# A change to a kernel

A Trainium2 kernel in raw Bass. Each change is traced through the code before it is run; then its result is given, and at the end why.

## The inputs

From the reference program:

~~~python
D_MODEL = 1024
BATCH = 1
SEQ = 512
DEPTH = 2
N_MIXERS = 2
PLE_DIM = 256
ATT_HEADS = 16
ATT_HEAD_DIM = 64
ATT_WIDTH = ATT_HEADS * ATT_HEAD_DIM
QUERY_BLOCK = 128
REC_HEADS = 8
REC_KEY_DIM = 128
REC_VAL_DIM = 128
REC_WIDTH = REC_HEADS * REC_KEY_DIM
REC_VWIDTH = REC_HEADS * REC_VAL_DIM
CHUNK = 64
N_ATT_LAYERS = (DEPTH + 1) // 2
N_REC_LAYERS = DEPTH // 2
EPS = 1e-6
DEPTH_2 = 1
GRID_W = 64
F32 = jnp.float32
HY_WIDTH = D_MODEL // 4
NA_HEAD_DIM = 64
NA_WIDTH = D_MODEL // 2
NA_HEADS = NA_WIDTH // NA_HEAD_DIM
POOL_WIDTH = D_MODEL // 4
POOL_WINDOWS = (2, 4, 8, 16)
POOL_GROUPS = len(POOL_WINDOWS)
POOL_GROUP_DIM = POOL_WIDTH // POOL_GROUPS
IN_WIDTH = 3 * HY_WIDTH + 3 * NA_WIDTH + POOL_WIDTH
SHORT_CONV = 3
FILTER_EMB = 33
FILTER_BANDS = (FILTER_EMB - 1) // 2
FILTER_HIDDEN = 64
DECAY_FAST = 0.3
DECAY_SLOW = 1.5
DECAY_TARGET = 1e-2
NA_KH_MAX = 8
NA_KW = 16
N_EXPERTS = 16
EC_CAPACITY = 2
EXPERT_FF = 2 * D_MODEL
_drawn_inputs = setup_inputs
def setup_inputs(seed=0):
    out = dict(first_inputs(seed))
    for name, value in second_inputs(seed + 1).items():
        if name != "x":
            out[name + "_2"] = value
    return out
def setup_inputs(seed=0):
    import zlib
    import numpy as np
    out = dict(_drawn_inputs(seed))
    spreads = {}
    factors = {'norm1_g_2': 3.758,
     'hy_short_b_2': 5.734,
     'hy_f_b1_2': 7.269,
     'hy_f_b2_2': 6.978,
     'hy_f_freq_2': 8.0,
     'na_rpb_2': 8.0,
     'mix_norm_g_2': 5.281,
     'norm2_g_2': 6.831,
     'final_g_2': 2.952}
    for name, (base, spread) in spreads.items():
        noise = np.random.default_rng([zlib.crc32(name.encode()), seed]).standard_normal(out[name].shape)
        drawn = base * np.exp(spread * noise) if base else spread * noise
        out[name] = __import__('jax').numpy.asarray(drawn.astype(out[name].dtype))
    for name, factor in factors.items():
        out[name] = (out[name] * factor).astype(out[name].dtype)
    return out
~~~

## The kernel

This version passes the check below. Parts that the changes do not touch are left out, as marked.

~~~python
from contextlib import ExitStack
import numpy as np
import concourse.bass as bass
from concourse import mybir
F32 = mybir.dt.float32
I32 = mybir.dt.int32
ALU = mybir.AluOpType
ACT = mybir.ActivationFunctionType
AX = mybir.AxisListType.X
P = 128
T = 512
TT = T // P
D = 1024
KT = D // P
EPS = 1e-6
AH, AD = 16, 64
RH = 8
LEVELS = 7
NH = 8
GW = 64
RPB_ROWS, RPB_COLS = 15, 31
NE = 16
CAP = 64
FF = 2048
PAIRS = NE // 2
WRING = 8
MOE_BANKS = 4
NEG = -1.0e30
# ... lines 29 to 46 left out
    slot = (np.arange(P) % CAP + 1).astype(np.float32)[:, None]
# ... lines 48 to 50 left out
        half = 1 << level
# ... lines 52 to 63 left out
    inverse = np.stack([np.cos(angle), np.sin(angle)]) / T
# ... lines 65 to 69 left out
    decay = np.exp(-lin[:, None] * deltas[None, :])
    decay = np.concatenate([decay, decay], axis=1)[token]
# ... lines 72 to 89 left out
    def bank(self, name):
        return self.banks[self.index[name] % len(self.banks)]
    def nth(self, name):
        return self.index[name] + 1
    def drained(self, name):
        return self.drain_sem[self.reader[name]], self.rank[name]
# ... lines 96 to 112 left out
def before_state(h):
    return [("q1", h + 2)] if h + 2 < RH else [("g1", 3 if h == RH - 2 else 5)]
def after_output(h):
# ... lines 116 to 122 stand in the diff
        yield (*name, 0), first
        yield (*name, 1), second
# ... lines 125 to 140 left out
    def tail(layer, middle=()):
# ... lines 142 to 147 left out
        out, gate = list(row_joint("out", layer, 4)), list(row_joint("gate", layer, 2))
# ... lines 149 to 164 left out
        for i in range(2):
            yield from pre(layer + 1, i)
            yield from ple(2 + i)
# ... lines 168 to 175 stand in the diff
        if i + 1 < TT:
# ... lines 177 to 180 left out
        for part in "abcd":
# ... lines 182 to 222 left out
    def scores(m):
        for b in range(2):
            for h in (2 * m, 2 * m + 1):
                yield ("s2", h, b), "dve"
# ... lines 227 to 238 stand in the diff
        for part in range(2):
# ... lines 240 to 243 left out
        for part in range(2):
            yield ("Z", j, part), "dve"
# ... lines 246 to 253 stand in the diff
            for n in range(2):
# ... lines 255 to 285 left out
        for half in range(2):
# ... lines 287 to 313 left out
    for half in range(2):
        yield ("y", NE - 1, half), "act"
        yield from added(PAIRS - 1, (half,))
def two_blocks(nc, a, out):
    ctx = ExitStack()
    with ctx:
        def sb(name, cols, dt=F32, rows=P):
            return ctx.enter_context(nc.sbuf_tensor(name, [rows, cols], dt))
        def sem(name):
            return ctx.enter_context(nc.semaphore(name))
        arena = sb("arena", 49152)
        def cut(off, *dims, rows=P):
            n = int(np.prod(dims))
            v = arena[0:rows, off:off + n]
            if len(dims) == 2:
                return v.rearrange("p (a b) -> p a b", a=dims[0])
            if len(dims) == 3:
                return v.rearrange("p (a b c) -> p a b c", a=dims[0], b=dims[1])
            return v
        H = cut(0, TT, D)
        UT0, UT = cut(28672, KT, T), cut(12288, KT, T)
        tri = [0, 128, 384, 768]
        v0 = cut(32768, TT, D)
# ... lines 337 to 358 left out
        i1 = cut(28672, TT, D)
# ... lines 360 to 369 left out
        zc, fwout = cut(39936, T, rows=33), cut(40448, T, rows=64)
        sine_x, sine_r, sine_1, sine_2 = [cut(off, T, rows=64) for off in (40960, 41472, 41984, 39936)]
# ... lines 372 to 377 stand in the diff
        odd_sum = [cut(31760 + 256 * n, 256) for n in range(2)]
        zrow, tmp2 = cut(40960, TT, 256), cut(41984, TT, 256)
        tmpA, tmpB = cut(41984, T), cut(42496, T)
        praw, psum_t, pdiff, invc = cut(43008, 2, T), cut(44032, T + 16), cut(44560, 2, T), cut(45584, 2, T)
        bias2 = [43008, 43008 + 640]
        strip_at, strip_w, strip_key, strip_bias = (0, 192, 448, 704), (192, 256, 256, 192), (0, 64, 192, 320), (256, 0, 0, 448)
# ... lines 384 to 404 left out
        cols = sb("cols", 93)
# ... lines 406 to 438 left out
        filled, by_act, by_dve = sem("filled"), sem("drained_act"), sem("drained_dve")
        led = Ledger(list(psum_jobs()), banks, by_act, by_dve)
        nth, drained = led.nth, led.drained
# ... lines 442 to 446 left out
# ... lines 447 to 460 stand in the diff
        joint_loaded = {}
        for s in range(4):
            for n, (tag, c0) in enumerate((("q0", 0), ("k0", D), ("g0", 3 * D))):
                if s < 2:
                    joint_loaded[tag, s] = sem(f"joint_{tag}_{s}")
# ... lines 466 to 469 left out
        half_slabs(("out", 0), a["att_w_out"], (12288, 16384), (("g0", 2, "d"), ("q0", 3, "d")))
        half_slabs(("gate", 0), a["ple_w_gate"][0], (36864, 20480), (("k0", 3, "d"), ("g0s", 7)))
# ... lines 472 to 479 stand in the diff
        rec_slab("g1", 0, 6144, ("i1", 7, 1))
# ... lines 481 to 485 left out
# ... lines 486 to 511 stand in the diff
# ... lines 512 to 514 left out
        def row_weights(tag, layer):
# ... lines 516 to 524 stand in the diff
            return [cut(slabs[(tag, j, half)][3], KT, P) for half in range(2)]
# ... lines 526 to 558 left out
        z_ready, prod_ready = sem("z_ready"), sem("product_ready")
        pool_ready, fsum = sem("pool_ready"), sem("filter_sums")
        fw_summed, bias_ready = sem("filter_weights_summed"), sem("bias_ready")
        edges_zeroed = sem("edges_zeroed")
        na_squared, hy_squared, pool_squared = sem("na_squared"), sem("hy_squared"), sem("pool_squared")
# ... lines 564 to 569 stand in the diff
# ... lines 570 to 572 left out
        def _(sp):
            def load_x(i):
                sp.dma_start(H[:, i, :], a["x"][P * i:P * i + P, :]).then_inc(x_loaded[i], 16)
            load_x(0)
            for name, (src, kt, n, at, after, loaded) in slabs.items():
                if isinstance(after, int):
                    sp.wait_ge(h_done, after)
                elif after is not None:
                    sp.wait_ge(filled, nth(after))
                if name == ("bias",):
                    sp.wait_ge(scratch_written, 32 * NH)
                    for group in range(16):
                        half, r = divmod(group, 8)
                        rows = bass.AP(a["bias_rows"].tensor, 8 * 32 * RPB_ROWS * half + 32 * r,
# ... lines 587 to 609 left out
            def slab_free(n):
                kind, e, r = EXPERT_SLABS[n]
                if n < LOOSE:
                    sp.wait_ge(w_read, n + 5)
                elif kind == "up" and r < 6:
                    sp.wait_ge(w_read, FREED_EARLY[kind, e, r | 1] + 8)
                elif kind == "up":
                    sp.wait_ge(ff_filled, 4 * e + 4)
                elif r < 3:
                    sp.wait_ge(w_read, FREED_EARLY[kind, e, r] + 8)
                else:
# ... lines 621 to 627 stand in the diff
                    sp.wait_ge(hy_squared, 2)
                elif n == 3:
                    sp.wait_ge(filled, nth(("o2", NH // 2 - 1)))
                elif n == 4:
                    sp.wait_ge(filled, nth(("out2", 3, 1, 1)))
                elif n == 7:
                    gate_row, up_row = [first_rows(tag, LOOSE) for tag in ("w_gate_2", "w_up_2")]
                    sp.dma_start(loose[0], gate_row).then_inc(last_loaded[0], 16)
                    for half in range(2):
                        sp.dma_start(loose[1 + half], up_row[:, 1024 * half:1024 * half + 1024]).then_inc(last_loaded[0], 16)
# ... lines 638 to 657 left out
            for i in range(TT):
                if i < 2:
                    sp.wait_ge(final_in, i + 1)
                else:
                    sp.wait_ge(last_scaled, i - 1)
                sp.dma_start(out[P * i:P * i + P, :], rows_out[:, i, :]).then_inc(out_written, 16)
            sp.wait_ge(out_written, 16 * TT)
        @block.gpsimd
        def _(pool):
            roots = [0]
            def tile_root(c):
                roots[0] += 1
# ... lines 670 to 677 stand in the diff
# ... lines 678 to 683 left out
            pool.dma_start(w_small, w_cols(wa, 4 * D, AH)).then_inc(forget_loaded, 16)
# ... lines 685 to 769 left out
            for h in range(RH):
# ... lines 771 to 778 left out
                if h == RH - 3:
                    pool.wait_ge(f_act, 2 * RH)
# ... lines 781 to 794 stand in the diff
                    pool.wait_ge(*drained(("s2", h - 2, 1)))
                raw = raw2[:, h, :].rearrange("p (r s c) -> p s r c", r=8, s=4)[:, ::-1, ::-1, ::-1]
                for at, first, n, w0 in ((0, 0, 4, 0), (256, 1, 3, 32), (448, 0, 3, 56)):
                    dst = cut(bias2[h % 2] + at, 64 * n).rearrange("p (s r c) -> p s r c", s=n, r=8)
                    win = window[:, w0:w0 + 8 * n].rearrange("p (s c) -> p s c", s=n)
                    pool.tensor_tensor(dst, raw[:, first:first + n], win[:, :, None, :].broadcast_to([P, n, 8, 8]), ALU.add
                                       ).then_inc(bias_ready, 1)
# ... lines 802 to 819 stand in the diff
# ... lines 820 to 834 left out
        def _(pe):
            def job_bank(name):
                if led.reused(name):
                    pe.wait_ge(*led.freed(name))
                return led.bank(name)
# ... lines 840 to 849 left out
            def channel_major(tag, m, w, c, xT):
                bank = job_bank((tag, m))
                for k in range(KT):
                    mm = pe.matmul(bank[:, :], w[:, k, c:c + P], xT[:, k, :], start=(k == 0), stop=(k == KT - 1))
                mm.then_inc(filled, 1)
# ... lines 855 to 862 left out
            def projection_cm(tag, slabs_, groups, xT):
                for m in range(groups):
                    if m % 4 == 0:
                        w = need_slab(pe, (tag, m // 4))
                    channel_major(tag, m, w, P * (m % 4), xT)
# ... lines 868 to 874 left out
            def row_product(name, x, w):
                bank = job_bank(name)
# ... lines 877 to 882 stand in the diff
                    lo, hi = row_weights(tag, layer)
                    t2, t4 = row_t2[layer], row_t4[layer]
# ... lines 885 to 947 left out
                if layer == 0:
                    follow()
# ... lines 950 to 959 stand in the diff
# ... lines 960 to 968 left out
            for k in range(KT):
                at = 64 * (k % 2)
                mm = pe.matmul(bank[at:at + AH, :], w_small[:, k, :], UT0[:, k, :], start=(k < 2), stop=(k >= KT - 2))
            mm.then_inc(filled, 1)
            def joint_projection(tag, j):
                n = JOINTS.index((tag, j))
                s1, s2, s4 = w_sums[n % 2]
# ... lines 976 to 1051 left out
                row_product(("i1", 1, 1), tile_1r[:, 0:4, :], wlo[:, 0:4, :])
                row_product(("i1", 2, 0), UT[:, 4:8, 0:P], wlo[:, 4:8, :])
                row_product(("i1", 2, 1), tile_1r[:, 4:8, :], wlo[:, 4:8, :])
# ... lines 1055 to 1059 left out
                row_product(("i1", 4, 1), tile_3r, t4)
# ... lines 1061 to 1136 left out
            def spectrum(tag, j, part, src):
                w = need_slab(pe, ("dft", part))
                bank = job_bank((tag, j, part))
                for odd in range(2):
                    for n in range(2):
# ... lines 1142 to 1168 stand in the diff
                        w, key = strip_w[strip], strip_key[strip]
# ... lines 1170 to 1175 left out
            def pair_transposes(m):
                for n in range(2):
                    h = 2 * m + n
                    pe.wait_ge(probs_scaled, AH + h + 1)
                    strips = [cut(prob2[n] + strip_at[s], strip_w[s]) for s in range(4)]
# ... lines 1181 to 1189 left out
            def pair_values2(m):
# ... lines 1191 to 1196 left out
                for step, (tile, at, q, w) in enumerate(((3, 768, 0, 128), (1, 256, 128, 256), (3, 896, 384, 128),
                                                         (0, 0, 0, 256), (2, 512, 256, 256))):
                    for n in range(2):
                        c = AD * (2 * m + n)
# ... lines 1201 to 1208 stand in the diff
                for k in range(KT):
# ... lines 1210 to 1230 left out
                    spectrum("Z", j, part, lambda i, part: zrow[:, i, :])
# ... lines 1232 to 1239 stand in the diff
                    for n in range(2):
                        bank = job_bank(("pooled", n))
                        pe.matmul(bank[:, :], poolw[:, P * n:P * n + P], pdiff[:, n, :], start=True, stop=True).then_inc(filled, 1)
                    pe.wait_ge(prod_ready, 1)
                    for n in range(2):
                        bank = job_bank(("conv", n))
                        inverse = [need_slab(pe, ("inverse", part)) for part in range(2)]
# ... lines 1247 to 1465 left out
        def _(act):
# ... lines 1467 to 1485 left out
            def copy(dst, name, src=None, scale=1.0, func=ACT.Identity):
                act.wait_ge(filled, nth(name))
                bank = led.bank(name)
                act.activation(dst, bank[:, :] if src is None else src(bank), func, scale=scale).then_inc(by_act, 1)
            def strip_major(x):
                return x.rearrange("p (s r c) -> p s r c", s=8, r=8)
            def token_order(x):
                return x.rearrange("p (r s c) -> p s r c", r=8, s=8)
# ... lines 1494 to 1638 left out
            for h in range(RH):
# ... lines 1640 to 1655 left out
                for tag, j in after_output(h):
                    if tag == "g1":
                        late_gate(j)
# ... lines 1659 to 1676 stand in the diff
# ... lines 1677 to 1681 left out
            for m in range(1, NH // 2 + 1):
# ... lines 1683 to 1689 stand in the diff
                        act.activation(sq_pool[:, n, :], led.bank(("pooled", n))[:, :], ACT.Square, scale=pscale[:, n:n + 1]
# ... lines 1691 to 1693 left out
                if m == NH // 2:
                    for n in range(2):
                        act.wait_ge(yh_ready, n + 1)
                        act.activation(mixT2[:, n, :], hy[:, n, 0:T], ACT.Identity, scale=gain_mix[:, n:n + 1]).then_inc(mix_scaled, 1)
                        act.activation(sq_hy[:, n, :], hy[:, n, 0:T], ACT.Square).then_inc(hy_squared, 1)
# ... lines 1699 to 1756 left out
        def _(dve):
            steps = [0]
            def step(ins):
                steps[0] += 1
                ins.then_inc(dve_step, 1)
                dve.wait_ge(dve_step, steps[0])
# ... lines 1763 to 1798 left out
            def copy(dst, name, src=None):
                dve.wait_ge(filled, nth(name))
                bank = led.bank(name)
                dve.tensor_copy(dst, bank[:, :] if src is None else src(bank)).then_inc(by_dve, 1)
# ... lines 1803 to 1822 left out
                def put(slot, c, part, more):
                    return dve.tensor_tensor(dst[slot][:, c], part, more, ALU.add)
# ... lines 1825 to 1863 left out
                    dve.tensor_tensor(i1[:, t, 0:512], led.bank(("i1", 2, t))[:, :], i1_first[t], ALU.add).then_inc(by_dve, 1)
            def i1_rows():
# ... lines 1866 to 1871 left out
                def part(x, t):
                    return x[:, :, P * t:P * t + P]
# ... lines 1874 to 1886 left out
                    return dve.tensor_tensor(dst, led.bank(("i1", p, t))[:, :], more, ALU.add)
                lo, hi = slice(0, 512), slice(512, 1024)
                first, second, fourth = i1_first, i1_second, i1_fourth
# ... lines 1890 to 1903 left out
            def row_weight(tag, layer, n):
# ... lines 1905 to 1914 stand in the diff
                    elif layer == 0:
                        dve.wait_ge(*drained(("k0", 3, "d")))
                    else:
                        dve.wait_ge(filled, nth(("g1", RH - 1)))
# ... lines 1919 to 1927 left out
                    ins = dve.tensor_tensor(t4 if tag == "gate" else lo[:, 4:8, :], lo[:, 4:8, :], t2, ALU.subtract)
                ins.then_inc(w_summed, 1)
            def input_weight(n):
                lo, hi = [cut(slabs[("i1", half)][3], KT, T) for half in range(2)]
# ... lines 1932 to 1938 stand in the diff
                    dve.wait_ge(*weights_summed("i1", 0, 1))
                    ins = dve.tensor_tensor(t2, hi[:, 4:8, :], t1, ALU.subtract)
                elif n == 4:
                    dve.wait_ge(filled, nth(("gate", 0, 7, 1)))
                    dve.wait_ge(*weights_summed("i1", 0, 2))
                    ins = dve.tensor_tensor(t4, lo[:, 4:8, :], t2, ALU.subtract)
# ... lines 1945 to 1950 stand in the diff
                    dve.wait_ge(filled, nth(name))
                    return dve.tensor_tensor(dst, led.bank(name)[:, :], more, ALU.add)
                def token_sums(tag, x, ns):
                    a11, a12, a21, a22 = x[:, 0:4, 0:256], x[:, 4:8, 0:256], x[:, 0:4, 256:512], x[:, 4:8, 256:512]
# ... lines 1955 to 2025 left out
                        dve.tensor_tensor(g[:, c], led.bank(("ple", layer, i, half))[:, :], g[:, c], ALU.mult).then_inc(by_dve, 1)
# ... lines 2027 to 2029 left out
                def rows(i):
                    if i >= 2:
                        dve.wait_ge(filled, nth(("u", layer + 1, i - 2, 1)))
                    pre(layer + 1, i, u_rows[i % 2])
# ... lines 2034 to 2097 left out
                if layer == 0:
                    input_weight(2)
# ... lines 2100 to 2106 stand in the diff
                for half in range(2):
# ... lines 2108 to 2254 left out
                dve.tensor_tensor(onorm, led.bank(("o1", h))[:, :].rearrange("p (c t) -> p c t", c=TT),
                                  r[:, :, None].broadcast_to([P, TT, P]), ALU.mult).then_inc(by_dve, 1)
# ... lines 2257 to 2285 left out
            def sum_filter_weights():
                wa, wb, d = fwout[:, 0:256], fwout[:, 256:512], sine_r[:, 0:256]
                dve.wait_ge(zc_loaded, 32)
                step(dve.tensor_tensor(d, wa, wb, ALU.subtract))
# ... lines 2290 to 2296 stand in the diff
                dve.wait_ge(*drained(("fh3", TT - 1)))
                first, second = fh[0:1, 0, 0:256], fh[0:1, 0, 256:512]
                step(dve.tensor_tensor(first, first, second, ALU.add))
                step(dve.tensor_scalar(first, first, 0.5, None, ALU.mult))
                dve.tensor_copy(second, first).then_inc(fsum, 1)
# ... lines 2302 to 2335 left out
            tail(1, UT, gain_u[2], [drained(("t1", RH - 1)), (head_gated, RH - 3)], filter_rows, True)
            def taps(m, dst, tmp):
# ... lines 2338 to 2344 stand in the diff
                dve.tensor_tensor(hy[:, 2 + m, 0:T], tmpA, tmpB, ALU.mult).then_inc(z_ready, 1)
# ... lines 2346 to 2353 stand in the diff
                m, r0 = g // 2, 64 * (g % 2)
# ... lines 2355 to 2363 left out
            def strip_major(x):
# ... lines 2365 to 2372 stand in the diff
                    for n in range(2):
                        dve.wait_ge(filled, nth(("pt2", 2 * m - 2 + n, 1)))
                for b in range(2):
                    for n in range(2):
                        h = 2 * m + n
                        dve.wait_ge(bias_ready, 3 * h + 3)
                        dve.wait_ge(filled, nth(("s2", h, b)))
# ... lines 2380 to 2386 stand in the diff
                dve.wait_ge(probs_in, 4 * AH + 8 * m)
                for n in range(2):
                    dve.tensor_scalar(nmx[:, 4 * n:4 * n + 4], mx[:, 4 * n:4 * n + 4], -1.0, None, ALU.mult).then_inc(scores_in, 1)
            def unfolded(n, dst):
                tag, j, part = SPECTRA[n]
                even, odd, c = led.bank(SPECTRA[n])[:, 0:256], odd_sum[n % 2], slice(256 * part, 256 * part + 256)
                dve.wait_ge(first_copied, len(JOINTS) + n + 1)
# ... lines 2394 to 2400 stand in the diff
                unfolded(n, fh)
            strip_scores(0)
            dve.wait_ge(*drained(SPECTRA[-1]))
# ... lines 2404 to 2414 left out
            dve.tensor_tensor(tmp2[:, upper, :], hi[:, lower, :], hi[:, upper, :], ALU.add).then_inc(prod_ready, 1)
            for m in range(1, NH // 2 + 1):
                for n in range(2):
# ... lines 2418 to 2421 left out
                        ins = dve.tensor_scalar(pr, pr, rinv[:, s:s + 1], None, ALU.mult)
# ... lines 2423 to 2429 stand in the diff
                        dve.tensor_scalar(mixT2[:, 6 + n, :], led.bank(("pooled", n))[:, :], pscale[:, n:n + 1],
# ... lines 2431 to 2462 left out
                    ins = dve.scalar_tensor_tensor(H[:, i, c], led.bank(("out2", i, half, g))[:, :], rstd[:, 3 * i + g:3 * i + g + 1],
                                                   H[:, i, c], ALU.mult, ALU.add)
# ... lines 2465 to 2531 left out
                dve.tensor_tensor(H[:, i, c], H[:, i, c], moe.bank(("add", q, i, half))[:, :], ALU.add).then_inc(moe_dve, 1)
# ... lines 2533 to 2587 left out
def kernel(**inputs):
# ... lines 2589 to 2617 left out
    a["bias_rows"] = nc.dram_tensor("bias_rows", (NH, 2, 8, 32 * RPB_ROWS), F32, kind="Internal").ap()
# ... lines 2619 to 2622 left out
~~~

## The check

Each version is built for the chip and then run in the instruction-level simulator with its race detector on. The run must end, and the outputs must be finite and agree with the reference within bounds. A version can fail by a data race, a semaphore race, a deadlock, NaN or inf, wrong values, a read of memory that it has not written, or a refusal by the build. The simulator fills memory that was never written with NaN and refuses most reads of bytes that still belong to an earlier tile.

## Change 1, to the kernel above

~~~diff
--- before.py
+++ after.py
@@ -116,7 +116,8 @@
     if h + 3 < RH:
         return [("f1", h + 3)]
     return {RH - 3: [("g1", 2)], RH - 2: [("g1", 4)], RH - 1: [("g1", 6), ("g1", 7)]}[h]
-EARLY_COLUMNS = [("hy", 4), ("hy", 5), ("pool", 0), ("pool", 1)]
+COLUMNS = [("hy", 4), ("pool", 0), ("hy", 0), ("hy", 2)] + [("qk", m) for m in range(NH // 2)]
+EARLY = 4
 SPECTRA = [(tag, j, part) for tag in ("H", "Z") for j in range(2) for part in range(2)]
 def psum_jobs():
     def rows(name, first, second):
@@ -168,8 +169,12 @@
         if layer == 0:
             yield from row_ending()
             return
+        yield ("cols", 0, "e"), "act"
         yield from pre(layer + 1, 2)
+        yield ("cols", 1, "e"), "act"
         yield from pre(layer + 1, 3)
+        yield ("cols", 2, "e"), "act"
+        yield ("cols", 3, "e"), "act"
     yield from pre(0, 0)
     for i in range(TT):
         yield ("v0", i, 0), "act"
@@ -227,12 +232,13 @@
     def out2(i, half):
         for g in (0, 2, 1):
             yield ("out2", i, half, g), "dve"
-    for tag, m in EARLY_COLUMNS:
-        yield (tag, m), "act"
-    for m in range(4):
-        yield ("hy", m), "act"
-    yield ("q2", 0), "act"
-    yield ("k2", 0), "dve"
+    def columns(n):
+        if n >= EARLY:
+            yield ("cols", n, "e"), "act"
+        for part in "bcd":
+            yield ("cols", n, part), "dve"
+    for n in range(EARLY + 1):
+        yield from columns(n)
     for i in range(TT):
         yield ("v2", i), "act"
     for j in range(2):
@@ -246,8 +252,7 @@
     yield from scores(0)
     for m in range(1, NH // 2 + 1):
         if m < NH // 2:
-            yield ("q2", m), "act"
-            yield ("k2", m), "dve"
+            yield from columns(EARLY + m)
         else:
             for n in range(2):
                 yield ("pooled", n), "dve"
@@ -372,6 +377,12 @@
         decay, hs, fh = cut(32768, TT, T), cut(34816, TT, T), cut(47104, TT, T)
         hy = cut(28672, 6, T + 2)
         v2 = cut(32768, TT, T)
+        cols_t = [cut(4096 + 1024 * n, 4, 256) for n in range(4)]
+        cols_s = [[cut(at, 4, P) for at in ats] for ats in
+                  ((34816, 35328, 35840), (38912, 39424, 39936), (10240, 10752, 11264), (8192, 8704, 11776))]
+        cols_set = (0, 1, 0, 1, 0, 2, 3, 2)
+        cols_first = [cut(at, 2, 256) for at in (36864, 37376, 37888, 38400, 37888, 35584, 36096, 35584)]
+        cols_u = [[cut(at, 256) for at in ((36352, 36608, 32272) if n <= EARLY else (34816, 35072, 35328))] for n in range(8)]
         q2 = [cut(36864 + 1024 * n, T) for n in range(2)]
         k2 = [cut(37376 + 1024 * n, T) for n in range(2)]
         raw2 = cut(38912, NH, 256)
@@ -447,14 +458,22 @@
         h_mixed, h_done = sem("h_mixed"), sem("h_done")
         misc = sem("misc_loaded")
         scaled = sem("rows_scaled")
-        slabs = {}
-        def slab(name, src, kt, n, at, after):
-            slabs[name] = (src, kt, n, at, after, sem("_".join(str(x) for x in ("loaded", *name))))
+        slabs, slab_turn = {}, {}
+        def slab(name, src, kt, n, at, after, follows=None):
+            if follows is None:
+                slabs[name] = (src, kt, n, at, after, sem("_".join(str(x) for x in ("loaded", *name))))
+                slab_turn[name] = 1
+            else:
+                slabs[name] = (src, kt, n, at, after, slabs[follows][-1])
+                slab_turn[name] = slab_turn[follows] + 1
+        def slab_landed(name):
+            return slabs[name][-1], 16 * slab_turn[name]
         def w_cols(w, c0, n):
             return w[:, c0:c0 + n].rearrange("(k p) n -> p k n", p=P)
-        def half_slabs(tag, w, places, after, c0=0):
+        def half_slabs(tag, w, places, after, c0=0, follows=None):
             for s in range(2):
-                slab((*tag, s), w_cols(w, c0 + 512 * s, 512), KT, 512, places[s], after[s])
+                slab((*tag, s), w_cols(w, c0 + 512 * s, 512), KT, 512, places[s], after[s],
+                     None if follows is None else (*follows, s))
         wa, wr, wi = a["att_w_in"], a["rec_w_in"], a["w_in_2"]
         p_cols = lambda layer: a["ple_w_proj"][layer].rearrange("(k p) n -> p k n", p=P)
         half_slabs(("v0",), wa, (4096, 8192), (None, None), 2 * D)
@@ -472,8 +491,8 @@
         slab(("ple", 0), p_cols(0), 2, D, 24576, ("o0", 7))
         def rec_slab(tag, pair, at, after):
             c0 = {"q1": 0, "f1": D, "g1": 3 * D}[tag] + 256 * pair
-            slab((tag, pair), w_cols(wr, c0, 256), KT, 256, at, after)
-        half_slabs(("i1",), wr, (4096, 8192), (("out", 0, 4, 1), ("gate", 0, 5, 1)), 2 * D)
+            slab((tag, pair), w_cols(wr, c0, 256), KT, 256, at, after, (tag, pair - 2) if pair >= 2 and (tag, pair) != ("g1", 3) else None)
+        half_slabs(("i1",), wr, (4096, 8192), (("out", 0, 4, 1), ("gate", 0, 5, 1)), 2 * D, ("v0",))
         rec_slab("f1", 0, 32768, TT)
         rec_slab("q1", 0, 34816, TT)
         rec_slab("f1", 1, 4096, ("i1", 7, 1))
@@ -486,26 +505,28 @@
         rec_slab("g1", 1, 34816, ("f1", 5))
         rec_slab("g1", 2, 4096, ("q1", 5))
         rec_slab("g1", 3, 6144, ("f1", 7))
-        half_slabs(("out", 1), a["rec_w_out"], (32768, 8192), (("g1", 3), ("o1", RH - 1)))
-        half_slabs(("gate", 1), a["ple_w_gate"][1], (20480, 24576), (("o1", RH - 1),) * 2)
-        slab(("ple", 1), p_cols(1), 2, D, 36864, ("o1", RH - 1))
+        half_slabs(("out", 1), a["rec_w_out"], (32768, 8192), (("g1", 3), ("o1", RH - 1)), 0, ("out", 0))
+        half_slabs(("gate", 1), a["ple_w_gate"][1], (20480, 24576), (("o1", RH - 1),) * 2, 0, ("gate", 0))
+        slab(("ple", 1), p_cols(1), 2, D, 36864, ("o1", RH - 1), ("ple", 0))
         rows_of = lambda x: x.rearrange("(k p) n -> p k n", p=P)
         slab(("decay",), rows_of(a["decay"]), TT, T, 32768, ("out", 1, 4, 1))
         for n in range(2):
             slab(("dft", n), rows_of(a["dft"][n]), TT, T // 2, 8192 + 1024 * n, ("out", 1, 4, 1))
-        slab(("hy", 1), w_cols(wi, 512, 256), KT, 256, 16384, ("out", 1, 4, 1))
+        slab(("hy", 4), w_cols(wi, 512, 256), KT, 256, 16384, ("out", 1, 4, 1))
         slab(("pool", 0), w_cols(wi, 2304, 256), KT, 256, 18432, ("out", 1, 4, 1))
+        slab(("hy", 0), w_cols(wi, 0, 256), KT, 256, 10240, ("out", 1, 4, 1))
+        slab(("hy", 2), w_cols(wi, 256, 256), KT, 256, 40960, ("fh3", TT - 1))
         slab(("q2", 0), w_cols(wi, 768, 256), KT, 256, 24576, ("gate", 1, 7, 1))
         slab(("k2", 0), w_cols(wi, 1280, 256), KT, 256, 26624, ("gate", 1, 7, 1))
         slab(("v2", 0), w_cols(wi, 1792, 512), KT, 512, 20480, ("gate", 1, 7, 1))
-        slab(("hy", 0), w_cols(wi, 0, 512), KT, 512, 4096, 2 * TT)
         slab(("count",), rows_of(a["inv_count"]), 2, T, 45584, ("u", 2, 3, 1))
-        slab(("bias",), None, NH, 256, 38912, ("u", 2, 3, 1))
-        for n in range(2):
-            slab(("inverse", n), rows_of(a["inverse"][n]), 2, T, 4096 + 1024 * n, ("hy", 3))
+        slab(("bias",), None, NH, 256, 38912, ("cols", EARLY, "d"))
         slab(("q2", 1), w_cols(wi, 1024, 256), KT, 256, 20480, ("v2", 3))
         slab(("k2", 1), w_cols(wi, 1536, 256), KT, 256, 22528, ("v2", 3))
-        half_slabs(("out2",), a["w_out_2"], (24576, 20480), (("k2", 1), ("k2", 3)))
+        slab(("out2", 0), w_cols(a["w_out_2"], 0, 512), KT, 512, 24576, ("cols", EARLY + 1, "d"))
+        for n in range(2):
+            slab(("inverse", n), rows_of(a["inverse"][n]), 2, T, 4096 + 1024 * n, ("cols", EARLY + 3, "d"))
+        slab(("out2", 1), w_cols(a["w_out_2"], 512, 512), KT, 512, 20480, ("cols", EARLY + 3, "d"))
         weight_rank = {name: n + 1 for n, name in enumerate(WEIGHT_SUMS)}
         row_rank = {name: n + 1 for n, name in enumerate(ROW_SUMS)}
         def weights_summed(*name):
@@ -516,9 +537,20 @@
             return [cut(slabs[(tag, layer, half)][3], KT, T) for half in range(2)]
         def quarter(x, k, late, t):
             return x[:, 4 * k:4 * k + 4, P * (2 * late + t):P * (2 * late + t) + P]
+        def column_weights(engine, n):
+            tag, m = COLUMNS[n]
+            if tag != "qk":
+                engine.wait_ge(*slab_landed((tag, m)))
+                w = cut(slabs[(tag, m)][3], KT, 256)
+                one, two = w[:, :, 0:P], w[:, :, P:2 * P]
+            else:
+                one, two = [cut(slabs[(x, m // 2)][3], KT, 256)[:, :, P * (m % 2):P * (m % 2) + P] for x in ("q2", "k2")]
+                for x in ("q2", "k2"):
+                    engine.wait_ge(*slab_landed((x, m // 2)))
+            return one[:, 0:4], one[:, 4:8], two[:, 0:4], two[:, 4:8]
         def need_slab(pe, name):
-            _, kt, n, at, _, loaded = slabs[name]
-            pe.wait_ge(loaded, 16)
+            _, kt, n, at, _, _ = slabs[name]
+            pe.wait_ge(*slab_landed(name))
             return cut(at, kt, n)
         def need_joint(engine, tag, j):
             engine.wait_ge(joint_loaded[tag, j % 2], 32 * (j // 2 + 1))
@@ -564,6 +596,7 @@
         mix_scaled, stat_added = sem("mix_scaled"), sem("squares_added")
         stat_mean, stat_root = sem("group_mean_set"), sem("group_root_set")
         yh_ready = sem("yh_ready")
+        cols_summed, cols_rows, bias_scaled = sem("column_weights_summed"), sem("column_rows_summed"), sem("bias_scaled")
         hy_edges, poolw_zero = sem("hy_edges"), sem("pool_weights_zeroed")
         rt_in, rt_exp, rt_out = sem("router_shifted"), sem("router_exponentials"), sem("affinities_ready")
         poolw_loaded = sem("pool_weights_loaded")
@@ -621,7 +654,7 @@
                     sp.wait_ge(moe_filled, moe.nth(("y", e)))
             for n in range(len(EXPERT_SLABS)):
                 if n == 0:
-                    sp.wait_ge(filled, nth(("k2", NH // 2 - 1)))
+                    sp.wait_ge(filled, nth(("cols", EARLY + 3, "d")))
                 elif n == 1:
                     sp.wait_ge(filled, nth(("conv", 1)))
                 elif n == 2:
@@ -670,8 +703,10 @@
                 pool.wait_ge(mean_set, roots[0])
                 pool.tensor_tensor(tile_rstd[:, c:c + 1], tile_mean[:, c:c + 1], minus_half, ALU.pow).then_inc(root_set, 1)
                 pool.wait_ge(root_set, roots[0])
-            def tail_roots():
+            def tail_roots(middle=None):
                 for c in range(2 * TT):
+                    if c == TT and middle is not None:
+                        middle()
                     tile_root(c)
             pool.memset(minus_half, -0.5).then_inc(half_set, 1)
             pool.wait_ge(half_set, 1)
@@ -781,14 +816,33 @@
                     pool.wait_ge(f_dve, RH)
                     pool.dma_start(zc, a["filter_z"]).then_inc(zc_loaded, 16)
                     pool.dma_start(fwout, a["hy_f_wout_2"]).then_inc(zc_loaded, 16)
+            def column_sums(n):
+                s1, s2, s4 = cols_s[cols_set[n]]
+                if n == 0:
+                    pool.wait_ge(filled, nth(("out", 1, 4, 1)))
+                elif n == 5:
+                    pool.wait_ge(filled, nth(("cols", 2, "d")))
+                elif n == 6:
+                    pool.wait_ge(filled, nth(SPECTRA[-1]))
+                elif n != 1:
+                    pool.wait_ge(filled, nth(("cols", n - 2, "d")))
+                a11, a12, a21, a22 = column_weights(pool, n)
+                pool.tensor_tensor(s1, a21, a22, ALU.add).then_inc(cols_summed, 1)
+                pool.wait_ge(cols_summed, 4 * n + 1)
+                pool.tensor_tensor(s2, s1, a11, ALU.subtract).then_inc(cols_summed, 1)
+                pool.tensor_tensor(a21, a11, a21, ALU.subtract).then_inc(cols_summed, 1)
+                pool.wait_ge(cols_summed, 4 * n + 2)
+                pool.tensor_tensor(s4, a12, s2, ALU.subtract).then_inc(cols_summed, 1)
             load_p(1)
-            tail_roots()
+            tail_roots(lambda: column_sums(0))
             pool.wait_ge(filled, nth(("ple", 1, 3, 1)))
             pool.memset(hy[:, :, 0:1], 0.0).then_inc(hy_edges, 1)
             pool.memset(hy[:, :, T + 1:T + 2], 0.0).then_inc(hy_edges, 1)
             pool.dma_start(w_small, a["w_router_2"].rearrange("(k p) n -> p k n", p=P)).then_inc(router_loaded, 16)
             pool.wait_ge(h_mixed, 8)
             load_row(a["final_g_2"])
+            for n in range(1, EARLY + 1):
+                column_sums(n)
             def head_bias(h):
                 pool.wait_ge(pool_ready, 4)
                 if h >= 2:
@@ -802,18 +856,21 @@
             def add_squares(total, part, *ready):
                 pool.wait_ge(*ready)
                 pool.tensor_tensor(total, total, part, ALU.add).then_inc(stat_added, 1)
-            pool.wait_ge(hy_edges, 2)
-            pool.wait_ge(filled, nth(("pool", 1)))
+            pool.wait_ge(filled, nth(("cols", 1, "d")))
+            pool.wait_ge(cols_summed, 4 * (EARLY + 1))
             zeroed = 0
             for n in range(2):
                 for rows, at in ((slice(64, P), 768), (slice(0, 64), 896)):
                     pool.memset(cut(pt2[n] + at, P)[rows, :], 0.0).then_inc(edges_zeroed, 1)
                     zeroed += 1
                     pool.wait_ge(edges_zeroed, zeroed)
-            pool.wait_ge(slabs[("bias",)][-1], 256)
+            pool.wait_ge(bias_scaled, 1)
             pool.wait_ge(tab_loaded, 16)
-            for h in range(NH):
-                head_bias(h)
+            for m in range(NH // 2):
+                head_bias(2 * m)
+                head_bias(2 * m + 1)
+                if m < 3:
+                    column_sums(EARLY + 1 + m)
             pool.wait_ge(router_loaded, 16)
             pool.wait_ge(const_loaded, 32)
             pool.tensor_tensor(w_small, w_small, gain_u[3][:, :, None].broadcast_to([P, KT, NE]), ALU.mult).then_inc(router_scaled, 1)
@@ -877,6 +934,30 @@
                 for k in range(4):
                     mm = pe.matmul(bank[:, :], x[:, k, :], w[:, k, :], start=(k == 0), stop=(k == 3))
                 mm.then_inc(filled, 1)
+            strips = lambda x: x.rearrange("p (s t) -> p s t", s=8)
+            def column_product(bank, c, w, x):
+                for k in range(4):
+                    mm = pe.matmul(strips(bank[:, c:c + 256]), w[:, k, :], x(k), start=(k == 0), stop=(k == 3))
+                return mm
+            def columns_early(n):
+                a11, a12, _, _ = column_weights(pe, n)
+                bank = job_bank(("cols", n, "e"))
+                column_product(bank, 0, a11, lambda k: strips(UT[:, k, :])[:, :, 0:32])
+                column_product(bank, 256, a12, lambda k: strips(UT[:, 4 + k, :])[:, :, 0:32]).then_inc(filled, 1)
+            def columns_late(n):
+                _, _, a21, a22 = column_weights(pe, n)
+                s1, s2, s4 = cols_s[cols_set[n]]
+                t1, t2, t3, t4 = [lambda k, t=t: strips(t[:, k, :]) for t in cols_t]
+                pe.wait_ge(cols_summed, 4 * n + 4)
+                if n == 0:
+                    pe.wait_ge(cols_rows, 8)
+                bank = job_bank(("cols", n, "b"))
+                column_product(bank, 0, s2, t2)
+                column_product(bank, 256, a21, t3).then_inc(filled, 1)
+                bank = job_bank(("cols", n, "c"))
+                column_product(bank, 0, s1, t1)
+                column_product(bank, 256, s4, lambda k: strips(UT[:, 4 + k, :])[:, :, 32:64]).then_inc(filled, 1)
+                column_product(job_bank(("cols", n, "d")), 0, a22, t4).then_inc(filled, 1)
             def tail(layer, follow, last_ready, middle=None):
                 def product(tag, p, t):
                     x = mixT[layer] if tag == "out" else hT2
@@ -950,10 +1031,10 @@
                     return
                 for i in range(2):
                     tile_done(("u", 2), i)
-                for n, name in enumerate(EARLY_COLUMNS):
+                for n in range(EARLY):
                     if n in (1, 2):
                         pre(layer + 1, n + 1, u_rows[(n + 1) % 2])
-                    some_rows(name, 0)
+                    columns_early(n)
             pe.wait_ge(const_loaded, 32)
             def v0_rows(i, half):
                 token_major(("v0", i, half), need_slab(pe, ("v0", half)), UT0, i)
@@ -1142,27 +1223,13 @@
                         mm = pe.matmul(bank[:, 256 * odd:256 * odd + 256], w[:, 2 * n + odd, P * j:P * j + P],
                                        src(2 * n + odd, part), start=(n == 0), stop=(n == 1))
                 mm.then_inc(filled, 1)
-            def some_rows(name, late):
-                tag, m = name
-                w = need_slab(pe, (tag, m // 4))
-                bank = led.bank(name) if late else job_bank(name)
-                grid_rows = lambda x: x.rearrange("p (s r c) -> p s r c", s=8, r=8)[:, :, 4 * late:4 * late + 4, :]
-                for k in range(KT):
-                    mm = pe.matmul(grid_rows(bank[:, :]), w[:, k, P * (m % 4):P * (m % 4) + P], grid_rows(UT[:, k, :]),
-                                   start=(k == 0), stop=(k == KT - 1))
-                if late:
-                    mm.then_inc(filled, 1)
             tail(1, None, drained(("t1", RH - 1)), filter_rows)
             for i in range(2, TT):
                 tile_done(("u", 2), i)
-            for name in EARLY_COLUMNS:
-                some_rows(name, 1)
-            projection_cm("hy", 1, 4, UT)
-            def pair_projection2(tag, m):
-                channel_major(tag, m, need_slab(pe, (tag, m // 2)), P * (m % 2), UT)
+            for n in range(EARLY):
+                columns_late(n)
             def pair_scores(m):
-                pe.wait_ge(*drained(("q2", m)))
-                pe.wait_ge(*drained(("k2", m)))
+                pe.wait_ge(*drained(("cols", EARLY + m, "d")))
                 for b in range(2):
                     both = [job_bank(("s2", 2 * m + n, b)) for n in range(2)]
                     for at, strip in ((0, 2 * b), (strip_w[2 * b], 2 * b + 1)):
@@ -1201,8 +1268,8 @@
                         mm = pe.matmul(bank[AD * n:AD * n + AD, q:q + w], v2[:, tile, c:c + AD], cut(pt2[n] + at, w),
                                        start=(step == 0), stop=(step == 4))
                 mm.then_inc(filled, 1)
-            pair_projection2("q2", 0)
-            pair_projection2("k2", 0)
+            columns_early(EARLY)
+            columns_late(EARLY)
             w = need_slab(pe, ("v2", 0))
             for i in range(TT):
                 bank = job_bank(("v2", i))
@@ -1232,8 +1299,8 @@
             pair_scores(0)
             for m in range(1, NH // 2 + 1):
                 if m < NH // 2:
-                    pair_projection2("q2", m)
-                    pair_projection2("k2", m)
+                    columns_early(EARLY + m)
+                    columns_late(EARLY + m)
                 else:
                     pe.wait_ge(pool_ready, 4)
                     pe.wait_ge(poolw_loaded, 64)
@@ -1659,18 +1726,21 @@
                     else:
                         forget_in(j)
             tail(1)
-            act.wait_ge(hy_edges, 2)
-            for tag, m in EARLY_COLUMNS + [("hy", m) for m in range(4)]:
-                row_of = hy[:, m, 1:T + 1] if tag == "hy" else praw[:, m, :]
-                copy(token_order(row_of), (tag, m), src=lambda b: strip_major(b[:, :]))
+            def columns_first(n):
+                if n in (4, 7):
+                    act.wait_ge(*drained(("cols", n - 2, "b")))
+                if n == 5:
+                    act.wait_ge(prod_ready, 1)
+                copy(cols_first[n], ("cols", n, "e"), src=lambda b: b[:, :].rearrange("p (a b) -> p a b", a=2))
             def odd_half(n):
                 if n >= 2:
                     act.wait_ge(*drained(SPECTRA[n - 2]))
                 act.wait_ge(filled, nth(SPECTRA[n]))
                 act.activation(odd_sum[n % 2], led.bank(SPECTRA[n])[:, 256:512], ACT.Identity).then_inc(first_copied, 1)
-            def queries(m):
-                copy(q2[m % 2], ("q2", m), scale=AD ** -0.5)
-            queries(0)
+            for n in range(EARLY + 1):
+                columns_first(n)
+            act.wait_ge(slabs[("bias",)][-1], 256)
+            act.activation(raw2, raw2, ACT.Identity, scale=AD ** 0.5).then_inc(bias_scaled, 1)
             for i in range(TT):
                 copy(v2[:, i, :], ("v2", i))
             for n in range(4):
@@ -1683,7 +1753,7 @@
                 for n in range(2):
                     softmax_exp(AH + 2 * m - 2 + n, [cut(prob2[n] + strip_at[s], strip_w[s]) for s in range(4)])
                 if m < NH // 2:
-                    queries(m)
+                    columns_first(EARLY + m)
                 else:
                     for n in range(2):
                         act.wait_ge(filled, nth(("pooled", n)))
@@ -1905,10 +1975,10 @@
                 lo, hi = row_weights(tag, layer)
                 t2, t4 = row_t2[layer], row_t4[layer]
                 if n == 3:
-                    dve.wait_ge(slabs[(tag, layer, 1)][-1], 16)
+                    dve.wait_ge(*slab_landed((tag, layer, 1)))
                     ins = dve.tensor_tensor(hi[:, 0:4, :], hi[:, 4:8, :], hi[:, 0:4, :], ALU.subtract)
                 elif n == 2:
-                    dve.wait_ge(slabs[(tag, layer, 0)][-1], 16)
+                    dve.wait_ge(*slab_landed((tag, layer, 0)))
                     dve.wait_ge(*weights_summed(tag, layer, 3))
                     if tag == "gate":
                         dve.wait_ge(filled, nth(("out", layer, 6, 1)))
@@ -1932,7 +2002,7 @@
                 t1, t2, t4 = i1_weights
                 if n == 1:
                     for half in range(2):
-                        dve.wait_ge(slabs[("i1", half)][-1], 16)
+                        dve.wait_ge(*slab_landed(("i1", half)))
                     dve.wait_ge(filled, nth(("out", 0, 4, 1)))
                     ins = dve.tensor_tensor(t1, hi[:, 0:4, :], lo[:, 0:4, :], ALU.subtract)
                 elif n == 2:
@@ -1945,6 +2015,42 @@
                 else:
                     ins = dve.tensor_tensor(hi[:, 0:4, :], hi[:, 4:8, :], hi[:, 0:4, :], ALU.subtract)
                 ins.then_inc(w_summed, 1)
+            def column_rows(i):
+                dve.wait_ge(*drained(("u", 2, i, 1)))
+                t1, t2, t3, t4 = [t.rearrange("p k (s r) -> p k s r", s=8)[:, :, :, 16 * (i - 2):16 * (i - 1)] for t in cols_t]
+                rows = lambda k, i: UT[:, 4 * k:4 * k + 4, :].rearrange("p k (s r) -> p k s r", s=8)[:, :, :, 16 * i:16 * i + 16]
+                b11, b12, b21, b22 = rows(0, i - 2), rows(0, i), rows(1, i - 2), rows(1, i)
+                dve.tensor_tensor(t1, b12, b11, ALU.subtract).then_inc(cols_rows, 1)
+                dve.tensor_tensor(t3, b22, b12, ALU.subtract).then_inc(cols_rows, 1)
+                dve.wait_ge(cols_rows, 4 * (i - 2) + 1)
+                dve.tensor_tensor(t2, b22, t1, ALU.subtract).then_inc(cols_rows, 1)
+                dve.wait_ge(cols_rows, 4 * (i - 2) + 3)
+                dve.tensor_tensor(t4, b21, t2, ALU.subtract).then_inc(cols_rows, 1)
+            def column_joint(n):
+                tag, m = COLUMNS[n]
+                u2, u3, u4 = cols_u[n]
+                first = cols_first[n]
+                part = lambda name, c: led.bank(("cols", n, name))[:, c:c + 256]
+                def put(slot, late, one, two):
+                    if tag == "qk":
+                        dst = (q2, k2)[slot][m % 2].rearrange("p (s t) -> p s t", s=8)[:, :, 32 * late:32 * late + 32]
+                        one, two = [x.rearrange("p (s t) -> p s t", s=8) for x in (one, two)]
+                    else:
+                        row_ = hy[:, m + slot, 1:T + 1] if tag == "hy" else praw[:, m + slot, :]
+                        dst = row_.rearrange("p (r s c) -> p s r c", r=8, s=8)[:, :, 4 * late:4 * late + 4, :]
+                        one, two = [x.rearrange("p (s r c) -> p s r c", s=8, r=4) for x in (one, two)]
+                    return dve.tensor_tensor(dst, one, two, ALU.add)
+                dve.wait_ge(*drained(("cols", n, "e")))
+                put(0, 0, first[:, 1, :], first[:, 0, :])
+                dve.wait_ge(filled, nth(("cols", n, "b")))
+                step(dve.tensor_tensor(u2, part("b", 0), first[:, 0, :], ALU.add))
+                dve.tensor_tensor(u3, part("b", 256), u2, ALU.add).then_inc(by_dve, 1)
+                dve.wait_ge(filled, nth(("cols", n, "c")))
+                step(dve.tensor_tensor(u4, part("c", 0), u2, ALU.add))
+                put(1, 1, part("c", 0), u3)
+                put(0, 1, part("c", 256), u4).then_inc(by_dve, 1)
+                dve.wait_ge(filled, nth(("cols", n, "d")))
+                put(1, 0, part("d", 0), u3).then_inc(by_dve, 1)
             def tail(layer, xT, gain, mix_ready, middle=None, strips=False):
                 rows_, lo, hi = y[layer], slice(0, 512), slice(512, D)
                 def product(dst, name, more):
@@ -2100,7 +2206,11 @@
                     input_weight(4)
                     i1_early_rows()
                     input_weight(3)
+                else:
+                    column_rows(2)
                 turned(3)
+                if layer == 1:
+                    column_rows(3)
             def v0_rows(i):
                 copy(v0[:, i, 512:1024], ("v0", i, 1))
             def turned0(i):
@@ -2290,7 +2400,7 @@
                 step(dve.tensor_tensor(wa, wa, wb, ALU.add))
                 dve.tensor_copy(wb, d).then_inc(fw_summed, 1)
             def filter_rows():
-                dve.wait_ge(slabs[("decay",)][-1], 16)
+                dve.wait_ge(*slab_landed(("decay",)))
                 for i in range(TT):
                     dve.wait_ge(filled, nth(("fh3", i)))
                     dve.tensor_tensor(fh[:, i, :], led.bank(("fh3", i))[:, :], decay[:, i, :], ALU.mult).then_inc(by_dve, 1)
@@ -2338,7 +2448,10 @@
                 step(dve.tensor_scalar(tmp, hy[:, m, 0:T], hyw[0][:, m:m + 1], hyw[3][:, m:m + 1], ALU.mult, ALU.add))
                 step(dve.scalar_tensor_tensor(tmp, hy[:, m, 1:T + 1], hyw[1][:, m:m + 1], tmp, ALU.mult, ALU.add))
                 step(dve.scalar_tensor_tensor(dst, hy[:, m, 2:T + 2], hyw[2][:, m:m + 1], tmp, ALU.mult, ALU.add))
-            dve.wait_ge(*drained(("hy", 3)))
+            for n in range(EARLY + 1):
+                column_joint(n)
+            dve.wait_ge(hy_edges, 2)
+            dve.wait_ge(*drained(("cols", EARLY, "d")))
             for m in range(2):
                 taps(2 + m, tmpA, tmpA)
                 taps(4 + m, tmpB, tmpB)
@@ -2346,8 +2459,7 @@
                 dve.wait_ge(z_ready, m + 1)
             for m in range(2):
                 taps(m, hy[:, 4 + m, 0:T], tmpA)
-            dve.wait_ge(*drained(("pool", 1)))
-            dve.wait_ge(slabs[("count",)][-1], 16)
+            dve.wait_ge(*slab_landed(("count",)))
             step(dve.memset(psum_t[:, 0:9], 0.0))
             step(dve.memset(tmpB, 1.0))
             for g, w in enumerate((2, 4, 8, 16)):
@@ -2365,8 +2477,6 @@
                 return x.rearrange("p (s r c) -> p s r c", s=8, r=8)
             def token_order(x):
                 return x.rearrange("p (r s c) -> p s r c", r=8, s=8)
-            def keys(m):
-                copy(k2[m % 2], ("k2", m))
             def strip_scores(m):
                 if m >= 1:
                     dve.wait_ge(probs_in, 4 * AH + 8 * m)
@@ -2380,7 +2490,7 @@
                         for s in (2 * b, 2 * b + 1):
                             w, at = strip_w[s], strip_w[s - 1] if s % 2 else 0
                             ins = dve.tensor_tensor_reduce(cut(prob2[n] + strip_at[s], w), led.bank(("s2", h, b))[:, at:at + w],
-                                                           cut(bias2[n] + strip_bias[s], w), 1.0, NEG, ALU.add, ALU.max,
+                                                           cut(bias2[n] + strip_bias[s], w), AD ** -0.5, NEG, ALU.add, ALU.max,
                                                            mx[:, 4 * n + s:4 * n + s + 1])
                         ins.then_inc(by_dve, 1)
                 dve.wait_ge(*drained(("s2", 2 * m + 1, 1)))
@@ -2394,7 +2504,6 @@
                 dve.tensor_tensor(dst[:, j, c], even, odd, ALU.add)
                 one, two = (odd, even) if part else (even, odd)
                 dve.tensor_tensor(dst[:, 2 + j, c], one, two, ALU.subtract).then_inc(by_dve, 1)
-            keys(0)
             for n in range(4):
                 unfolded(n, hs)
             for n in range(4, 8):
@@ -2423,7 +2532,7 @@
                     ins.then_inc(probs_scaled, 1)
                     dve.wait_ge(probs_scaled, AH + h + 1)
                 if m < NH // 2:
-                    keys(m)
+                    column_joint(EARLY + m)
                 else:
                     for n in range(2):
                         dve.wait_ge(pool_squared, n + 1)
~~~

### Trace

1. Hunks in order.
 - Job list: `COLUMNS`, `EARLY = 4`; each column pair becomes "e" (act) and "b", "c", "d" (dve). The four early "e" jobs move around `pre(2)` and `pre(3)`.
 - New buffers: `cols_t` 4096..8192, `cols_s`, `cols_first`, `cols_u`.
 - Slabs: shared load semaphores via `follows` and `slab_turn`; hy/pool/q2/k2/out2/inverse/bias are re-placed or re-gated.
 - New semaphores: `cols_summed`, `cols_rows`, `bias_scaled`.
 - Pool: `column_sums`. PE: `columns_early`, `columns_late`. ACT: `columns_first` and scaling of `raw2`. DVE: `column_rows`, `column_joint`, score scale `AD ** -0.5`.

2. Is the seven-product algebra right? a11 and a12 are the first 128 columns (k 0..3, 4..7); a21 and a22 are the second. s1=a21+a22, s2=s1-a11, s3=a11-a21 (in place in a21), s4=a12-s2. t1=b12-b11, t2=b22-t1, t3=b22-b12, t4=b21-t2. Bank e holds a11·b11 and a12·b21, whose sum is the early first output. u2=P1+s2t2 and u3=u2+s3t3. The late second output is u3+s1t1, the late first is u2+s1t1+s4b22, and the early second is u3+a22t4. Expanding the last gives a21b11+a22b21. All signs hold.

3. Layout: UT is strip-major, 8 strips of 64. Tile i takes 16 columns per strip, so tiles 0,1 are [0:32] and tiles 2,3 are [32:64]. `cols_t` slices `16*(i-2)` fill 8×32=256 columns. For hy the destination picks `4*late:4*late+4` of r; for q2/k2 it picks `32*late`. They agree with the matmul order.

4. PSUM use: two groups of four matmuls share a bank, columns 0..255 then 256..511. The Trainium skill says a new `first_mm` clears the written bits of the whole bank but not its data. The first group has already issued all four matmuls, so nothing is lost. DVE reads one PSUM operand per instruction (`part("c", 0), u3`), which is legal. The last reader of b is the u3 instruction, of c `put(0, 1, ...)`, of d the final put; each carries `by_dve`.

5. Do PE job order and list order agree? PE: e0, pre 2, e1, pre 3, e2, e3, then bcd of 0..3, then e4, b4, c4, d4. The list is the same. At m=1..3 both give e, b, c, d. Could the ranks break if ACT drained "u" of layer 2, since ACT copies e0 only after `tail(1)`? The DVE tail alone takes `xT`, `gain` and `strips` (`tail(1, UT, gain_u[2], ...)`), so UT is apparently written by DVE; the deciding lines of `pre` are left out. With DVE draining, `drained(("u", 2, i, 1))` also orders DVE's own UT writes ahead of `column_rows`.

6. Pool sums, first trips. n=0 waits "out 1 4 1" and the hy 4 slab, with no dependence on later roots. It adds counts 1..4, and PE waits 4. n=1 uses the other set; n=2 waits "cols 0 d", n=3 "cols 1 d", n=4 "cols 2 d", protecting sets 0,1,0. n=5 takes 10240..11776, the hy 0 slab, after "cols 2 d". n=6 takes 8192..9216 (dft) after the last spectrum and 11776..12288. n=7 reuses set 2 after "cols 5 d". In each, the `4 * n + 1` and `4 * n + 2` waits order s1→s2→s4.

7. `cols_first` and q2: entries 0..3 cover 36864..38912, entry 4 is 37888 again. `if n in (4, 7)` waits `drained(("cols", n - 2, "b"))`, after u2, the last reader. q2[0], k2[0] (36864, 37376) overlay entries 0,1, already read by the same DVE stream. For n=5, 35584 lies in hs and waits `prod_ready`. q2[0] at n=6 overwrites pair 0 data after `strip_scores(0)` waited for every s2 fill. The n≥5 `cols_u` overlays hs after DVE's product instructions; whether PE later reads hs rather than zrow and tmp2 is in left-out lines.

8. Are the DVE chains ordered? u2 and u4 go through `step`. u3 is written between them, and the wait on u4's count follows it in the in-order Vector queue; the skill calls VectorE strict FIFO. For `column_rows`, t1, t3, t2, t4 give counts 1..4, then 5..8; t2 waits 1 and t4 waits 3. PE waits 8.

9. Deadlock? Pool runs bias 0,1, sums 5, bias 2,3, sums 6, bias 4,5, sums 7. Bias 2 waits s2 (0,1) drained, needing only column 4 and bias 0. Bias 4 waits pair 1, needing sums 5 only. PE's column 7 needs sums 7, behind strip_scores(1). No cycle. On SP, bias waits "cols 4 d", whose slabs q2 0 and k2 0 stand earlier; ACT waits 256 there, after copying e4. Count waits "u 2 3 1", which needs pool 0, also earlier.

10. Score scaling: raw2 becomes 8·raw, window adds 0 or a mask, and the reduce multiplies the sum by 1/8, provided its scalar multiplies after the add; that equals q·k/8+bias. Pool waits `bias_scaled` before reading raw2. The bias slab, 38912..40960, follows "cols 4 d", after set 1's last use in column 3.

11. Shared load semaphores: i1 reuses v0's and waits 32; it issues after "out 0 4 1", long after v0 was consumed. g1 3 is excluded, fitting: g1 1 is still needed by g1 2 after output 5. The other pairs depend on partly unseen lines. The waits become `slab_landed`, and bias keeps 256.

12. Overwrites. hy 2 at 40960 waits fh3, the last reader of the sine buffers; tmpA, tmpB, zrow come after column 3. out2 0 waits "cols 5 d", inverse and out2 1 wait "cols 7 d", and so does expert slab 0. The pt2 zeroing waits "cols 1 d", the readers of 16384..20480. `column_rows(2)` writes 4096..8192, where the old hy 0 slab waited `h_done` 2*TT. Could row 3's data still be there? DVE must prepare tile 3 before `turned(3)`, but whether before `column_rows(2)` is in left-out lines. Likewise the free state of 34816 at "out 1 4 1" is supported by the decay and dft slabs already using that release.

13. Forecast: no printed line yields a fault. The riskiest new access is the early write of `cols_t` (with set 0 at 34816). No printed line fully closes the `cols_t` write; the closest are `drained(("u", 2, i, 1))` and DVE program order. If anything fails, a data race there would be met first. The version is expected to pass.

Verdict before the run: it passes the check (chance of passing: 72 in 100).

### Result

The version passed the check. It also gave the right result on a Trainium2 chip.

## Why change 1 passed

A near version failed with a data race:

~~~text
RaceCondition: Serialization hazard (Pool instruction with Q7 core 4 writing SBUF partitions 64-79 then Pool instruction with Q7 core 0 writing SBUF partitions 64-79): the earlier instruction is Pool instruction #347 and engine Pool is only synchronized with Pool instructions through #345 when the current instruction issues; two Q7 cores both reading, or both writing, the same 16 SBUF partitions at the same time can corrupt data and hang the Pool engine (seen on trn2 hardware). Make the Pool engine wait for the earlier instruction's completion before it issues the current one.
Earlier instruction:
[cut]
~~~

From that version to this one:

~~~diff
--- before.py
+++ after.py
@@ -858,4 +858,5 @@
                 pool.tensor_tensor(total, total, part, ALU.add).then_inc(stat_added, 1)
             pool.wait_ge(filled, nth(("cols", 1, "d")))
+            pool.wait_ge(cols_summed, 4 * (EARLY + 1))
             zeroed = 0
             for n in range(2):
~~~

The tightest spot is on Pool. `column_sums(EARLY)` ends with s4, written by `pool.tensor_tensor(s4, a12, s2, ALU.subtract)` over all partitions, and `column_sums` itself does not wait for it: its last inner wait is `4 * n + 2`. The next Pool compute instruction is a memset on `slice(64, P)`. Its Q7 cores count from partition 64, so core 0 serves 64-79, which core 4 served in s4.

`pool.wait_ge(cols_summed, 4 * (EARLY + 1))` demands 20, all four results of columns 0 to 4, before the memset issues. The near version lacks only that line. Its message has core 4 then core 0 on partitions 64-79, with Pool synchronized through #345 and #347 unfinished. That fits s2, a21, s4 as #345 to #347, likely, since the message does not name the lines. `filled` on `("cols", 1, "d")` proves only columns 0 and 1 done.

The Trainium skill's GPSIMD page adds that consecutive Pool instructions are no barrier between cores. In the kernel before, the removed `pool.wait_ge(hy_edges, 2)` did this job after the edge memsets. Later `column_sums` calls stand among head-bias instructions on all `P` partitions, so their cores match.

The trace in hindsight. The forecast was right. No step decided it on the real ground: step 6 checked the waits inside `column_sums`, and step 12 said only that "The pt2 zeroing waits "cols 1 d"", without the `cols_summed` wait of 20 beside it.

Step 9 is false twice. "needing only column 4 and bias 0": the b loop is outer, so head 1's b=0 reduce precedes `("s2", 0, 1)` and waits `bias_ready` 6, hence bias 1 too. "needing sums 5 only": pair 1 also needs `bias_ready` 12, biases 2 and 3. Both are issued earlier on Pool, so no cycle follows.

Step 1 is false where it lists the pool, q2 and k2 slabs as "re-placed or re-gated": their slab lines stand unchanged in the diff. Nothing later rests on it.

Steps 5, 7, 11 and 12 rested on left-out lines. The pass settles step 12's `cols_t` doubt for the simulator.

To carry over. When Pool instructions on all partitions are newly placed before one starting at partition 64, check that Pool waits for the last one's completion count, because the Q7 cores are counted from the operand's start partition.
